# A change to a kernel

A Trainium2 kernel in Tile for eight cores. Each change is traced through the code before it is run; then its result is given, and at the end why.

## The inputs

From the reference program:

~~~python
D_MODEL = 1024
BATCH = 1
SEQ = 256
DEPTH = 1
DEC_BATCH = 1
DEC_SEQ = 1024
PAST_LEN = 128
N_META = 16
ATTN_WIDTH = D_MODEL // 2
POOL_WIDTH = D_MODEL // 2
MIX_WIDTH = ATTN_WIDTH + POOL_WIDTH
N_ATTN_HEADS = 4
ATTN_DV = ATTN_WIDTH // N_ATTN_HEADS
ATTN_DQK = ATTN_DV // 2
QK_COLS = N_ATTN_HEADS * 2 * ATTN_DQK
POOL_WINDOWS = (2, 4, 8, 16)
N_POOL_GROUPS = len(POOL_WINDOWS)
POOL_GROUP = POOL_WIDTH // N_POOL_GROUPS
IN_COLS = 2 * QK_COLS + ATTN_WIDTH + POOL_WIDTH
D_FF = 2816
N_BUCKETS = 32
MAX_DISTANCE = 128
Q_BLOCK = 128
EPS = 1e-6
kernel_name = "hymba_diffattn_pool_macaron_encoder"
_drawn_inputs = setup_float32
def setup_float32(seed: int = 0) -> dict:
    key = jax.random.key(0)
    ks = jax.random.split(key, 32)
    f32 = jnp.float32
    def nrm(k, shape, scale):
        return jax.random.normal(k, shape, f32) * scale
    def gain(k, shape):
        return 1.0 + 0.02 * jax.random.normal(k, shape, f32)
    return {
        "x_prompt": nrm(ks[0], (BATCH, SEQ, D_MODEL), 1.0),
        "x_sample": nrm(ks[1], (DEC_BATCH, DEC_SEQ, D_MODEL), 1.0),
        "meta_tokens": nrm(ks[2], (N_META, D_MODEL), 1.0),
        "rel_bias_table": nrm(ks[3], (N_BUCKETS, N_ATTN_HEADS), 0.5),
        "norm_ffn1": gain(ks[4], (DEPTH, D_MODEL)),
        "ffn1_w_gate": nrm(ks[5], (DEPTH, D_MODEL, D_FF), D_MODEL ** -0.5),
        "ffn1_w_up": nrm(ks[6], (DEPTH, D_MODEL, D_FF), D_MODEL ** -0.5),
        "ffn1_w_down": nrm(ks[7], (DEPTH, D_FF, D_MODEL), D_FF ** -0.5),
        "norm_mix": gain(ks[8], (DEPTH, D_MODEL)),
        "w_in": nrm(ks[9], (DEPTH, D_MODEL, IN_COLS), D_MODEL ** -0.5),
        "lambda_q1": nrm(ks[10], (DEPTH, ATTN_DQK), 0.1),
        "lambda_k1": nrm(ks[11], (DEPTH, ATTN_DQK), 0.1),
        "lambda_q2": nrm(ks[12], (DEPTH, ATTN_DQK), 0.1),
        "lambda_k2": nrm(ks[13], (DEPTH, ATTN_DQK), 0.1),
        "subln_gain": gain(ks[14], (DEPTH, ATTN_DV)),
        "pool_w": nrm(ks[15], (DEPTH, N_POOL_GROUPS, POOL_GROUP, POOL_GROUP), POOL_GROUP ** -0.5),
        "pool_scale": 1.0 + 0.1 * jax.random.normal(ks[16], (DEPTH, POOL_WIDTH), f32),
        "w_out": nrm(ks[17], (DEPTH, MIX_WIDTH, D_MODEL), MIX_WIDTH ** -0.5),
        "norm_ffn2": gain(ks[18], (DEPTH, D_MODEL)),
        "ffn2_w_gate": nrm(ks[19], (DEPTH, D_MODEL, D_FF), D_MODEL ** -0.5),
        "ffn2_w_up": nrm(ks[20], (DEPTH, D_MODEL, D_FF), D_MODEL ** -0.5),
        "ffn2_w_down": nrm(ks[21], (DEPTH, D_FF, D_MODEL), D_FF ** -0.5),
        "norm_final": gain(ks[22], (D_MODEL,)),
    }
def setup_float32(seed=0):
    import zlib
    import numpy as np
    out = dict(_drawn_inputs(seed))
    spreads = {}
    factors = {'norm_ffn1': 5.617,
     'norm_mix': 2.991,
     'lambda_q1': 200.0,
     'subln_gain': 119.135,
     'norm_ffn2': 25.93,
     'norm_final': 22.502,
     'lambda_q2': 64.0,
     'lambda_k2': 33.496,
     'pool_scale': 7.147}
    for name, (base, spread) in spreads.items():
        noise = np.random.default_rng([zlib.crc32(name.encode()), seed]).standard_normal(out[name].shape)
        drawn = base * np.exp(spread * noise) if base else spread * noise
        out[name] = __import__('jax').numpy.asarray(drawn.astype(out[name].dtype))
    for name, factor in factors.items():
        out[name] = (out[name] * factor).astype(out[name].dtype)
    return out
def setup_inputs():
    return {k: jnp.asarray(v).astype(jnp.bfloat16) for k, v in setup_float32(0).items()}
~~~

## The kernel

This version passes the check below. Parts that the changes do not touch are left out, as marked.

~~~python
import math
import numpy as np
import concourse.bass as bass
import concourse.tile as tile
from concourse import mybir
from concourse.replica_groups import get_hbm_peer
BF = mybir.dt.bfloat16
FH = mybir.dt.float16
F32 = mybir.dt.float32
AF = mybir.ActivationFunctionType
ALU = mybir.AluOpType
PSUM = bass.MemoryType.PSUM
CORES8 = ("core_a", "core_b", "hbm")
GROUPS = [list(range(8))]
EPS = 1e-6
LNEXP = "natural_log_exp_and_others"
SILU = "silu_and_others"
NR = 162
NQ = 160
NLINE = 2304
MSCALE = 2.0 ** -6
def input_shard_spec():
    return {
        "x_sample": (None, ("core_a", "core_b"), None),
        "x_prompt": (None, ("core_a", "core_b"), None),
        "meta_tokens": (("core_a", "core_b"), None),
        "ffn1_w_gate": (None, None, "hbm"),
        "ffn1_w_up": (None, None, "hbm"),
        "ffn1_w_down": (None, "hbm", None),
    }
def _bucket(rel):
    ret = np.where(rel > 0, 16, 0)
    n = np.abs(rel)
    nf = np.maximum(n, 1).astype(np.float32)
    large = 8 + (np.log(nf / np.float32(8)) / np.float32(math.log(16.0)) * np.float32(8)).astype(np.int32)
    large = np.minimum(large, 15)
    return ret + np.where(n < 8, n, large)
def _onehot():
    rel = np.arange(NLINE) - 1039
    b = _bucket(rel)
    return (b[None, :] == np.arange(32)[:, None]).astype(np.float32)
def _counts():
    out = np.zeros((8, 4, NQ), np.float32)
    for r in range(8):
        for g, w in enumerate((2, 4, 8, 16)):
            for base, n, length, lo in ((16 + 128 * r, 128, 1040, 0), (16 + 32 * r, 32, 272, 128)):
                pos = base + np.arange(n)
                c = np.clip(pos + w // 2, 0, length) - np.clip(pos - w // 2, 0, length)
                out[r, g, lo:lo + n] = 1.0 / c
    return out.reshape(8, 4 * NQ)
def kernel(tc, ins, outs):
    nc = tc.nc
    act, dve, pe, pool, sp = nc.scalar, nc.vector, nc.tensor, nc.gpsimd, nc.sync
    DOWN = 0.5 / MSCALE
    with tc.tile_pool(name="const", bufs=1) as cp, tc.tile_pool(name="gu", bufs=8) as gup, tc.tile_pool(
        name="dn", bufs=4
    ) as dnp, tc.tile_pool(name="work", bufs=1) as wk, tc.tile_pool(name="rot", bufs=2) as rot, tc.tile_pool(
        name="psO", bufs=2, space=PSUM
    ) as pO, tc.tile_pool(name="psS", bufs=2, space=PSUM) as pS, tc.tile_pool(name="psA", bufs=2, space=PSUM) as pA:
        def bank(pool_):
            return pool_.tile([128, 512], F32, name="bk", tag="t")
        def quads(pool_):
            return pool_.tile([128, 4, 128], F32, name="bk4", tag="t")
        def two():
            return pS.tile([128, 2, 512], F32, name="bk2", tag="t")
        ms_cm = tc.manual_schedule(engines={mybir.EngineType.PE, mybir.EngineType.DVE, mybir.EngineType.Activation, mybir.EngineType.Pool})
        ms_cm.__enter__()
        xs = wk.tile([128, 2, 1024], BF, name="xs", tag="hall")
        xp = wk.tile([68, 1024], BF, name="xp", tag="xp0")
        vecs = cp.tile([38, 128], BF, name="vecs")
# ... lines 71 to 76 left out
        def load_w(nm, c, n=256):
            t = gup.tile([128, 8, 256], BF, name="w", tag="w")
            ld = sp.dma_start(out=t[:, :, 0:n], in_=ins[nm][0].rearrange("(k p) f -> p k f", p=128)[:, :, c * 256:c * 256 + n])
            return t, ld
        def load_gu(pref, c, n=256):
            return [load_w(pref + nm, c, n) for nm in ("_w_gate", "_w_up")]
        def load_dn2(c):
            t = dnp.tile([128, 22, 256], BF, name="wd", tag="wd")
            ld = sp.dma_start(out=t[:], in_=ins["ffn2_w_down"][0].rearrange("(f p) d -> p f d", p=128)[:, :, c * 256:(c + 1) * 256])
            return t, ld
        gu1 = [load_gu("ffn1", c) for c in range(4)]
        idb = cp.tile([128, 128], BF, name="idb")
# ... lines 89 to 93 left out
        idr = cp.tile([128, 128], FH, name="idr")
        pool.memset(idr[:], 1.0)
        pool.affine_select(out=idr[:], in_=idr[:], pattern=[[1, 128]], compare_op=ALU.is_equal, fill=0.0, base=-127, channel_multiplier=1)
        ones = cp.tile([128, 128], BF, name="ones")
        dve.memset(ones[:], 1.0)
        onef = cp.tile([1, 1], F32, name="onef")
        dve.memset(onef[:], 1.0)
        epsc = cp.tile([128, 1], F32, name="epsc")
# ... lines 102 to 105 left out
        tab = cp.tile([32, 4], BF, name="tab")
        pool.dma_start(out=tab[:], in_=ins["rel_bias_table"][:, :])
        oh = wk.tile([32, 1472], BF, name="oh", tag="recv")
        pool.dma_start(out=oh[:, 0:1168], in_=oneh[:, bass.ds(pid * (-128) + 896, 1168)])
        pool.dma_start(out=oh[:, 1168:1472], in_=oneh[:, bass.ds(pid * (-32) + 992, 304)])
        vec2 = cp.tile([30, 128], BF, name="vec2")
# ... lines 112 to 116 left out
        lamv = cp.tile([128, 4, 64], BF, name="lamv")
        for i, nm in enumerate(("lambda_q1", "lambda_k1", "lambda_q2", "lambda_k2")):
            pool.dma_start(out=lamv[:, i, :], in_=ins[nm][:, :].to_broadcast([128, 64]))
        rc = cp.tile([128, 4, NQ], F32, name="rc")
        pool.dma_start(out=rc[:].rearrange("p g t -> p (g t)"), in_=cnts[bass.ds(pid, 1), :].to_broadcast([128, 4 * NQ]))
        pw = cp.tile([128, 4, 128], BF, name="pw")
        pool.dma_start(out=pw[:], in_=ins["pool_w"][0].rearrange("g c d -> c g d"))
        psc = cp.tile([128, 512], BF, name="psc")
        pool.dma_start(out=psc[:], in_=ins["pool_scale"][:, :].to_broadcast([128, 512]))
        pws = cp.tile([128, 4, 128], FH, name="pws")
        gv = cp.tile([128, 38], F32, name="gv")
        gs8 = cp.tile([128, 1], F32, name="gs8")
        def rms_scale(pss, n, name, scaled=True):
            lg = wk.tile([128, n], F32, name="lg" + name, tag="rm")
            act.activation(lg[:], pss, AF.Ln, bias=epsc[:], scale=1.0 / 1024)
            rs = wk.tile([128, n], F32, name="rs" + name, tag="rs")
            ex = act.activation(rs[:], lg[:], AF.Exp, scale=-0.5)
            if not scaled:
                return rs, None, ex
            rm = wk.tile([128, n], F32, name="rm" + name, tag="rm")
            dve.tensor_scalar(out=rm[:], in0=rs[:], scalar1=MSCALE, scalar2=None, op0=ALU.mult)
            return rs, rm, ex
        def ffn_up(src, n, chunks, stats, emit_m, fp, ko=range(8)):
# ... lines 140 to 142 left out
            for (wg, wu), cols in chunks:
                for j in range(cols // 128):
# ... lines 145 to 150 left out
                    t1 = fp.tile([128, n], F32, name="t1")
                    t2 = fp.tile([128, n], F32, name="t2")
                    sg = fp.tile([128, n], F32, name="sg")
# ... lines 154 to 161 left out
        xT = wk.tile([128, 8, 2, NR], BF, name="xT", tag="big0")
        xg = wk.tile([128, 8, N2], FH, name="xg", tag="big1")
        sqx = wk.tile([128, 8, N2], BF, name="sqx", tag="h1")
        m = wk.tile([128, 11, 2, NR], FH, name="m", tag="m")
# ... lines 166 to 171 left out
        f1_cm = tc.tile_pool(name="f1", bufs=2)
        f1 = f1_cm.__enter__()
        if True:
# ... lines 175 to 187 left out
            def stats1():
                pt, k0, k1 = pts.pop()
                act.activation(xT[:, k0:k1], pt[:, 0:k1 - k0], AF.Copy)
                pss = bank(pA)[:, 0:N2]
                for k in range(8):
                    pe.matmul(pss, lhsT=ones[:], rhs=sqx[:, k, :], start=k == 0, stop=k == 7)
                rs, rm, ex = rms_scale(pss, N2, "1")
                act.preload_act_table_set(SILU)
                return rs, rm
            def side_vecs():
                pv2 = two()[:, 0, :].bitcast(BF)
                pe.transpose(pv2[:, 0:29], vec2[0:29, :], idb[0:29, 0:29])
                dve.tensor_copy(gv[:, 8:37], pv2[:, 0:29])
                dve.tensor_scalar(out=gs8[:], in0=gv[:, GS:GS + 1], scalar1=0.8, scalar2=None, op0=ALU.mult)
            lsb = wk.tile([4, 1472], BF, name="lsb", tag="hall")
            lineS = nc.dram_tensor("bias_line_s", [4, 1168], BF)
            lineP = nc.dram_tensor("bias_line_p", [4, 304], BF)
            def side_line():
                for i in range(0, 1472, 1024):
                    n = min(1024, 1472 - i)
                    pl = two()
                    for j in range(0, n, 512):
                        nn = min(512, n - j)
                        pe.matmul(pl[0:4, j // 512, 0:nn], lhsT=tab[:], rhs=oh[:, i + j:i + j + nn], start=True, stop=True)
                    dve.tensor_copy(lsb[:, i:i + n], pl[0:4].rearrange("p b j -> p (b j)")[:, 0:n])
                pool.dma_start(out=lineS[:, :], in_=lsb[:, 0:1168])
                pool.dma_start(out=lineP[:, :], in_=lsb[:, 1168:1472])
            Wr = cp.tile([128, 4, 1040], BF, name="Wr")
            Wpr = cp.tile([128, 272], BF, name="Wpr")
            coef = cp.tile([128, 2], F32, name="coef")
            epso = cp.tile([128, 1], F32, name="epso")
            def lambda_work():
                lp = cp.tile([128, 2, 64], F32, name="lp")
                lsum = cp.tile([128, 2], F32, name="lsum")
                lam = cp.tile([128, 3], F32, name="lam")
                dve.tensor_tensor(out=lp[:], in0=lamv[:, 0::2, :], in1=lamv[:, 1::2, :], op=ALU.mult)
                dve.tensor_reduce(out=lsum[:], in_=lp[:], axis=mybir.AxisListType.X, op=ALU.add)
                le = cp.tile([128, 2], F32, name="le")
# ... lines 226 to 232 left out
                dve.scalar_tensor_tensor(out=epso[:], in0=coef[:, 0:1], scalar=EPS, in1=coef[:, 0:1], op0=ALU.mult, op1=ALU.mult)
            dn1, dn2 = [], []
            win, wvp = {}, []
            def load_wvp(i):
                t = dnp.tile([128, 8, 512], BF, name="wvp", tag="wd")
                wvp.append(t)
                return sp.dma_start(out=t[:], in_=ins["w_in"][0].rearrange("(k p) f -> p k f", p=128)[:, :, i * 512:(i + 1) * 512])
            def chunks1():
                for c in range(6):
                    if c < 4:
                        yield gu1[c], 256
                    else:
                        yield gu1[c], 256 if c < 5 else 128
                    if c == 0:
                        for pt, k0, k1 in pts:
                            act.activation(xT[:, k0:k1], pt[:, 0:k1 - k0], AF.Copy)
                        for i in range(2):
                            t = dnp.tile([128, 11, 512], BF, name="wd1", tag="wd")
                            sp.dma_start(out=t[:], in_=ins["ffn1_w_down"][0].rearrange("(f p) d -> p f d", p=128)[:, :, i * 512:(i + 1) * 512])
                            dn1.append(t)
                        gu1.append(load_gu("ffn1", 4))
                    if c == 2:
                        side_vecs()
                    if c == 3:
                        side_line()
                    if c == 1:
                        gu1.append(load_gu("ffn1", 5, 128))
                    if c >= 2:
                        for i in {2: (2, 3), 3: (0, 1)}.get(c, ()):
# ... lines 262 to 264 left out
            def emit_m1(f, t2, sg):
                for i, off in ((0, par_d * NR), (1, NR - par_d * NR)):
                    dve.tensor_tensor(out=m[:, f, i, :], in0=t2[:, bass.ds(off, NR)], in1=sg[:, bass.ds(off, NR)], op=ALU.mult)
            ffn_up(xg, N2, chunks1(), stats1, emit_m1, f1)
        f1_cm.__exit__(None, None, None)
        h1 = wk.tile([128, 8, NR], F32, name="h1", tag="h1")
        ug = wk.tile([128, 8, NR], FH, name="ug", tag="ug")
        xch = wk.tile([128, 8, NR], F32, name="xch", tag="xch")
        recv = wk.tile([128, 8, NR], F32, name="recv", tag="recv")
        r2 = wk.tile([128, 8, NR], F32, name="r2", tag="h2")
        with tc.collective(replica_groups=GROUPS, shared_outs=[recv[:]], sems=4, alternate_barrier_sems=True) as cc:
            for d in range(8):
                ps = bank((pA, pO)[d % 2])[:, 0:NR]
                for f in range(11):
                    pe.matmul(ps, lhsT=dn1[d // 4][:, f, d % 4 * 128:d % 4 * 128 + 128], rhs=m[:, f, 1, :], start=f == 0, stop=f == 10)
                xc = act.activation(xch[:, d, :], ps, AF.Copy, scale=DOWN)
                if d == 3:
                    xcp = xc
# ... lines 283 to 293 left out
        for i in range(4):
            sl = slice(2 * i, 2 * i + 2)
            radds.append(pool.tensor_tensor(out=r2[:, sl, :], in0=recv[:, sl, :], in1=xT[:, sl, bass.ds(par_p, 1), :].squeeze(2), op=ALU.add))
        pss = bank(pA)[:, 0:NR]
        sq_prev = None
        for d in range(8):
            ps = bank(pO)[:, 0:NR]
            for f in range(11):
                pe.matmul(ps, lhsT=dn1[d // 4][:, f, d % 4 * 128:d % 4 * 128 + 128], rhs=m[:, f, 0, :], start=f == 0, stop=f == 10)
            dve.scalar_tensor_tensor(out=h1[:, d, :], in0=ps, scalar=DOWN, in1=r2[:, d, :], op0=ALU.mult, op1=ALU.add)
            dve.tensor_scalar(out=ug[:, d, :], in0=h1[:, d, :], scalar1=gv[:, G2 + d:G2 + d + 1], scalar2=None, op0=ALU.mult)
            sq = rot.tile([128, NR], BF, name="sqh")
            act.activation(sq[:], h1[:, d, :], AF.Square)
            if sq_prev is not None:
                pe.matmul(pss, lhsT=ones[:], rhs=sq_prev[:], start=d == 1, stop=False)
            sq_prev = sq
        def hold(ld, ins_):
            tc.add_manual_dep(ld.ins, ins_.ins.name, mybir.DependencyInfo(mybir.DependencyClass.Sync, mybir.DependencyReason.DATA), reason="prefetch behind the exchange")
        hold(sp.dma_start(out=Wr[:], in_=bass.AP(lineS, 0, [[1, 128], [1168, 4], [1, 1040]])), xcp)
        for b in range(4):
            hold(sp.dma_start(out=Wpr[32 * b:32 * b + 32, :], in_=bass.AP(lineP, (3 - b) * 304, [[1, 32], [1, 272]])), xcp)
        hold(load_wvp(3), xc)
        def load_wo(j):
            t = dnp.tile([128, 8, 512], BF, name="wo", tag="wd")
            wo.append(t)
            return sp.dma_start(out=t[:], in_=ins["w_out"][0].rearrange("(k p) f -> p k f", p=128)[:, :, j * 512:(j + 1) * 512])
        wo, gu2 = [], []
        def prefetch(c, after):
            gu2.append(load_gu("ffn2", c))
            for _, ld in gu2[c]:
                hold(ld, after)
        prefetch(0, xc)
        hold(load_wo(0), xc)
        kT = [wk.tile([128, 2, 128], FH, name=f"kT{i}") for i in range(2)]
        kpT = wk.tile([128, 4, 34], FH, name="kpT")
        qT = wk.tile([128, 4, NQ], FH, name="qT")
        vsp = wk.tile([128, 2, 512], FH, name="vsp", tag="xp0")
        vs, vp = vsp[:, 0, :], vsp[0:34, 1, :]
        pT = wk.tile([128, 4, NR], FH, name="pT")
        hsrc = wk.tile([128, 4, 34], FH, name="hsrc")
        kall = wk.tile([128, 2, 8, 2, 128], FH, name="kall", tag="big0")
        kpall = wk.tile([128, 8, 4, 34], FH, name="kpall", tag="m")
        vall = wk.tile([128, 8, 512], FH, name="vall", tag="big1")
        vpt = wk.tile([128, 2, 512], FH, name="vpt", tag="xp1")
        vma = wk.tile([16, 512], FH, name="vma")
        hall = wk.tile([128, 10, 4, 34], FH, name="hall", tag="hall")
        dve.memset(hall[:, 9], 0.0)
        cx_cm = tc.collective(replica_groups=GROUPS, shared_outs=[kall[:], kpall[:], vall[:], vpt[:], vma[:], hall[:, 1:9]], sems=8)
        cx = cx_cm.__enter__()
        def gather(i, dst, src, pat):
            cx.remote_dma_broadcast_einops(dst, src, remote_sem=cx.sems[i], repeat=pat)
            cx.wait_inc(cx.sems[i], 16, acquire=[dst])
        def proj(ps, i, n):
            for k in range(8):
                pe.matmul(ps, lhsT=win[i // 2][:, k, i % 2 * 128:i % 2 * 128 + 128], rhs=ug[:, k, 0:n], start=k == 0, stop=k == 7)
        kb = [two() for _ in range(2)]
        ph = [kb[h // 2][:, h % 2, 0:NR] for h in range(4)]
        for k in range(7):
            for h in range(4):
                pe.matmul(ph[h], lhsT=win[2 + h // 2][:, k, h % 2 * 128:h % 2 * 128 + 128], rhs=ug[:, k, :], start=k == 0, stop=False)
            if k == 3:
                pe.matmul(pss, lhsT=ones[:], rhs=sq_prev[:], start=False, stop=True)
        rs2, _, _ = rms_scale(pss, NR, "2", False)
        for h in range(4):
            pe.matmul(ph[h], lhsT=win[2 + h // 2][:, 7, h % 2 * 128:h % 2 * 128 + 128], rhs=ug[:, 7, :], start=False, stop=True)
        for i in range(2):
            dve.tensor_tensor(out=kpT[:, 2 * i:2 * i + 2, :], in0=kb[i][:, :, 128:NR], in1=rs2[:, 128:NR].unsqueeze(1).to_broadcast([128, 2, 34]), op=ALU.mult)
        gather(0, kpall[:], kpT[:], "R p h t -> S p R h t")
        for i in range(2):
            dve.tensor_tensor(out=kT[i][:], in0=kb[i][:, :, 0:128], in1=rs2[:, 0:128].unsqueeze(1).to_broadcast([128, 2, 128]), op=ALU.mult)
            gather(1 + i, kall[:, i], kT[i][:], "R p h t -> S p R h t")
        pc = bank(pA)
        rsc = wk.tile([128, 2], F32, name="rsc")
        for h in range(4):
            pk = bank(pO)
            proj(pk[:, 0:NQ], h, NQ)
            dve.scalar_tensor_tensor(out=qT[:, h, ::-1], in0=pk[:, 0:NQ], scalar=0.125, in1=rs2[:, 0:NQ], op0=ALU.mult, op1=ALU.mult)
            if h == 0:
                pe.matmul(pc[:, 0:1], lhsT=rs2[0:1, 0:128], rhs=onef[:], start=True, stop=True)
                pe.matmul(pc[0:34, 1:2], lhsT=rs2[0:1, 128:NR], rhs=onef[:], start=True, stop=True)
                rcp = dve.tensor_copy(rsc[:, 0:1], pc[:, 0:1])
                dve.tensor_copy(rsc[0:34, 1:2], pc[0:34, 1:2])
        hold(load_wo(1), rcp)
        def project_v(n, c0):
            pvv = bank(pA)
            for k in range(8):
                pe.matmul(pvv[0:n, :], lhsT=ug[:, k, c0:c0 + n], rhs=wvp[0][:, k, :], start=k == 0, stop=k == 7)
            return pvv
        def send_v(i, pvv):
            t, n = ((vs, 128), (vp, 34))[i]
            act.activation(t[0:n, :], pvv[0:n, :], AF.Copy, scale=rsc[0:n, i:i + 1])
            if i == 0:
                gather(6, vall[:], vs, "R p f -> S p R f")
                return
            for j in range(2):
                gather(3 + j, vpt[:, j, :], vp[16 * j:16 * j + 16, :], "R p f -> S (R p) f")
            gather(5, vma[:], vp[32:34, :], "R p f -> S (R p) f")
        mix = wk.tile([128, 8, NQ], FH, name="mix")
        pooled = wk.tile([128, 4, NQ], FH, name="pooled")
        h2 = wk.tile([128, 8, NQ], F32, name="h2", tag="h2")
        xg2 = wk.tile([128, 8, NQ], FH, name="xg2", tag="ug")
        sq2 = wk.tile([128, 8, NQ], BF, name="sq2", tag="xch2")
        gated = []
        with tc.tile_pool(name="att", bufs=2) as at:
            Lm = at.tile([128, 2, 4, 16], F32, name="Lm", bufs=1)
            mmin = at.tile([128, 2, 4], F32, name="mmin", bufs=1)
            class Item:
                def __init__(self, h):
                    self.h, self.P, self.S = h, [None, None], [None, None]
                    self.s = at.tile([128, 2], F32, name="s")
                def mm(self, cs=range(2)):
                    if self.h is None:
                        S = two()
                        self.S = [S, S]
                        for c in range(2):
                            r = slice(64 * c, 64 * c + 64)
                            for h in range(4):
                                b = 32 * (3 - h)
                                pe.matmul(S[b:b + 32, c, 16:272].rearrange("p (r j) -> p r j", r=8), lhsT=qT[r, h, 0:32], rhs=kpall[r, :, h, 0:32], start=True, stop=True, tile_position=(64 * c, b))
                                pe.matmul(S[b:b + 32, c, 0:16], lhsT=qT[r, h, 0:32], rhs=kpall[r, :, h, 32:34], start=True, stop=True, tile_position=(64 * c, b))
                        for h in range(4):
                            for c in range(2):
                                r = slice(64 * c, 64 * c + 64)
                                pe.matmul(S[:, c, 288 + 16 * h:304 + 16 * h], lhsT=qT[r, h, 32:160], rhs=kpall[r, :, h, 32:34], start=True, stop=True)
                        return
                    for c in cs:
                        r = slice(64 * c, 64 * c + 64)
                        self.S[c] = two()
                        for b in range(2):
                            pe.matmul(self.S[c][:, b, :].rearrange("p (r j) -> p r j", r=4), lhsT=qT[r, self.h, 32:160], rhs=kall[r, self.h // 2, 4 * b:4 * b + 4, self.h % 2, :], start=True, stop=True)
                def soft(self, c):
                    S, h = self.S[c], self.h
                    L = at.tile([128, 1040], F32, name="L")
                    mm = at.tile([128, 2], F32, name="mm")
                    self.P[c] = at.tile([128, 1040], FH, name=f"P{c}")
                    if h is None:
                        if c == 0:
                            for i in range(2):
                                dve.scalar_tensor_tensor(out=Lm[:, i], in0=S[:, i, 288:352].rearrange("p (h j) -> p h j", h=4), scalar=-1.0, in1=Wr[:, :, 0:16], op0=ALU.mult, op1=ALU.subtract)
                            dve.tensor_reduce(out=mmin[:], in_=Lm[:], axis=mybir.AxisListType.X, op=ALU.min)
                        dve.tensor_tensor_reduce(out=L[:, 0:272], in0=S[:, c, 0:272], in1=Wpr[:], scale=-1.0, scalar=3.0e38, op0=ALU.add, op1=ALU.min, accum_out=mm[:, 0:1])
                        sc = at.tile([128, 2], F32, name="sc")
                        P = self.P[c]
                        act.activation(P[:, 0:256].rearrange("p (j r q) -> p r j q", j=2, r=8), L[:, 16:272].rearrange("p (r j q) -> p r j q", j=2, r=8), AF.Exp, bias=mm[:, 0:1], scale=-1.0, accum_out=sc[:, 0:1])
                        act.activation(P[:, 256:272], L[:, 0:16], AF.Exp, bias=mm[:, 0:1], scale=-1.0, accum_out=sc[:, 1:2])
                        self.sc = getattr(self, "sc", []) + [sc]
                        return
                    dve.tensor_copy(L[:, 0:16], Lm[:, c, h, :])
                    dve.tensor_tensor_reduce(out=L[:, 16:1040], in0=S[:].rearrange("p b j -> p (b j)"), in1=Wr[:, h, 16:1040], scale=-1.0, scalar=mmin[:, c, h:h + 1], op0=ALU.add, op1=ALU.min, accum_out=mm[:, 1:2])
                    act.activation(self.P[c][:], L[:], AF.Exp, bias=mm[:, 1:2], scale=-1.0, accum_out=self.s[:, c:c + 1])
                def diags(self):
                    if self.h is None:
                        for c in range(2):
                            dve.tensor_tensor(out=self.s[:, c:c + 1], in0=self.sc[c][:, 0:1], in1=self.sc[c][:, 1:2], op=ALU.add)
                    self.dg = []
                    al = at.tile([128, 2], F32, name="al")
                    dve.reciprocal(out=al[:], in_=self.s[:])
                    for c in range(2):
                        t = at.tile([128, 128], FH, name=f"dg{c}")
                        dve.tensor_scalar(out=t[:], in0=idr[:], scalar1=al[:, c:c + 1], scalar2=coef[:, c:c + 1], op0=ALU.mult, op1=ALU.mult)
                        self.dg.append(t)
                def turn(self, grp):
                    if grp == 0:
                        self.aT = at.tile([128, 9, 128], FH, name="aT")
                    groups = [[(0, 128), (128, 128), (256, 16)], [], []] if self.h is None else [
                        [(16 + 128 * i, 128) for i in range(4)], [(16 + 128 * i, 128) for i in range(4, 8)], [(0, 16)]]
                    bl = groups[grp]
                    if not bl:
                        return
                    b0 = 4 * grp
                    if grp == 2:
                        self.po = quads(pO)
                        pa = self.po[:, 2:3]
                    else:
                        pa = (getattr(self, "pa0", None) if grp == 0 else None) or quads(pA)
                    for i, (lo, n) in enumerate(bl):
                        for c in range(2):
                            pe.matmul(pa[0:n, i, :], lhsT=self.P[c][:, lo:lo + n], rhs=self.dg[c][:], start=c == 0, stop=c == 1)
                    full = sum(1 for _, n in bl if n == 128)
                    for i0, i1, n in ((0, full, 128), (full, len(bl), 16)):
                        if i1 > i0:
                            src, dst = pa[0:n, i0:i1, :], self.aT[0:n, b0 + i0:b0 + i1, :]
                            if grp == 1:
                                self.evac1 = lambda src=src, dst=dst: dve.tensor_copy(dst, src)
                            else:
                                act.activation(dst, src, AF.Copy)
                def values(self):
                    if self.h is None:
                        self.po = quads(pO)
                    po = self.po
                    first = None
                    if self.h is None:
                        for h in range(4):
                            for j in range(2):
                                i = pe.matmul(po[:, 0, 32 * h:32 * h + 32], lhsT=vpt[:, j, h * 128:(h + 1) * 128], rhs=self.aT[:, j, 32 * h:32 * h + 32], start=j == 0, stop=False)
                                first = first or i
                            pe.matmul(po[:, 0, 32 * h:32 * h + 32], lhsT=vma[:, h * 128:(h + 1) * 128], rhs=self.aT[0:16, 2, 32 * h:32 * h + 32], start=False, stop=True)
                    else:
                        h = self.h
                        for b in range(8):
                            pe.matmul(po[:, 0, :], lhsT=vall[:, b, h * 128:(h + 1) * 128], rhs=self.aT[:, b, :], start=b == 0, stop=False)
                        pe.matmul(po[:, 0, :], lhsT=vma[:, h * 128:(h + 1) * 128], rhs=self.aT[0:16, 8, :], start=False, stop=True)
                    return first
                def keep(self, n):
                    self.pa0 = quads(pA)
                    for _ in range(n):
                        pe.matmul(self.pa0[:, 0, :], lhsT=ones[:], rhs=ones[:], start=True, stop=True)
                def square(self):
                    self.sq = at.tile([128, 128], BF, name="sqo")
                    act.activation(self.sq[:], self.po[:, 0, :], AF.Square)
                def norm(self):
                    pe.matmul(self.po[:, 1, :], lhsT=ones[:], rhs=self.sq[:], start=True, stop=True)
                def scale(self):
                    lg = at.tile([128, 128], F32, name="lgo")
                    act.activation(lg[:], self.po[:, 1, :], AF.Ln, bias=epso[:], scale=1.0 / 128)
                    self.rs = at.tile([128, 128], F32, name="rso")
                    act.activation(self.rs[:], lg[:], AF.Exp, scale=-0.5)
                def mixed(self):
                    po, rs = self.po, self.rs
                    if self.h is None:
                        dst, a, b = mix[:, 0:4, 128:160], po[:, 0, :].rearrange("p (h i) -> p h i", h=4), rs[:].rearrange("p (h i) -> p h i", h=4)
                    else:
                        dst, a, b = mix[:, self.h, 0:128], po[:, 0, :], rs[:]
                    dve.scalar_tensor_tensor(out=dst, in0=a, scalar=gs8[:], in1=b, op0=ALU.mult, op1=ALU.mult)
            pks = []
            def pool_projection():
                pks.extend([bank(pO)[:, 0:3 * NR].rearrange("p (g t) -> p g t", g=3), bank(pA)[:, 0:NR].unsqueeze(1)])
                for g in range(4):
                    for k in range(8):
                        pe.matmul(pks[g // 3][:, g % 3, :], lhsT=wvp[1][:, k, g * 128:(g + 1) * 128], rhs=ug[:, k, :], start=k == 0, stop=k == 7)
            def pool_send():
                dve.tensor_tensor(out=pT[:, 0:3, :], in0=pks[0], in1=rs2[:].unsqueeze(1).to_broadcast([128, 3, NR]), op=ALU.mult)
                dve.tensor_tensor(out=pT[:, 3:4, :], in0=pks[1], in1=rs2[:].unsqueeze(1), op=ALU.mult)
                for a, b in ((0, 0), (8, 120), (16, 128), (24, 152)):
                    pool.tensor_copy(hsrc[:, :, a:a + 8], pT[:, :, b:b + 8])
                pool.tensor_copy(hsrc[:, :, 32:34], pT[:, :, 160:162])
                gather(7, hall[:, 1:9], hsrc[:], "R p g t -> S p R g t")
                cx_cm.__exit__(None, None, None)
            def pool_branch():
                st = wk.tile([128, 4, 192], F32, name="st", tag="xch")
                pool.tensor_copy(st[:, :, 8:136], pT[:, :, 0:128])
                pool.tensor_copy(st[:, :, 152:184], pT[:, :, 128:160])
                pool.tensor_copy(hall[:, 0, :, 8:16].rearrange("p g (r m) -> p g r m", r=4), hall[:, 5:9, :, 32:34].rearrange("p r g m -> p g r m"))
                pool.tensor_copy(hall[:, 0, :, 24:32], hall[:, 0, :, 8:16])
                for a, d, b in ((0, 0, 8), (136, 2, 0), (144, 0, 24), (184, 2, 16)):
                    pool.tensor_copy(st[:, :, a:a + 8], hall[:, bass.ds(pid + d, 1), :, b:b + 8].squeeze(1))
                cs, width = st, 192
                for g, w in enumerate((2, 4, 8, 16)):
                    half = w // 2
                    nw = width - half
                    nx = wk.tile([128, 4, 192], F32, name=f"pl{g}", tag=("recv", "pl1")[g % 2])
                    pool.tensor_tensor(out=nx[:, g:4, 0:nw], in0=cs[:, g:4, 0:nw], in1=cs[:, g:4, half:half + nw], op=ALU.add)
                    cs, width = nx, nw
                    tmp = wk.tile([128, NQ], F32, name="ptmp")
                    pool.tensor_tensor(out=tmp[:, 0:128], in0=nx[:, g, 8 - half:136 - half], in1=rc[:, g, 0:128], op=ALU.mult)
                    pool.tensor_tensor(out=tmp[:, 128:160], in0=nx[:, g, 152 - half:184 - half], in1=rc[:, g, 128:160], op=ALU.mult)
                    pool.tensor_tensor(out=pooled[:, g, :], in0=tmp[:], in1=pT[:, g, 0:NQ], op=ALU.subtract)
            def pool_mix():
                for b in range(2):
                    pg = quads(pA)
                    for i in range(2):
                        pe.matmul(pg[:, 2 * i:2 * i + 2, :].rearrange("p a b -> p (a b)")[:, 0:NQ], lhsT=pws[:, 2 * b + i, :], rhs=pooled[:, 2 * b + i, :], start=True, stop=True)
                    act.activation(mix[:, 4 + 2 * b:6 + 2 * b, :], pg[:].rearrange("p (i a) b -> p i (a b)", i=2)[:, :, 0:NQ], AF.Copy)
            acc = {}
            def w_out(ks, ds, first, last):
                for d in ds:
                    for k in ks:
                        pe.matmul(acc[d], lhsT=wo[d // 4][:, k, d % 4 * 128:d % 4 * 128 + 128], rhs=mix[:, k, :], start=first and k == ks[0], stop=last and k == ks[-1])
            def add(src, d, n, base):
                dve.tensor_tensor(out=h2[:, d:d + n, :], in0=src, in1=base[:, d:d + n, 0:NQ], op=ALU.add)
            items = [Item(None)] + [Item(h) for h in range(4)]
            ALLBUT3 = (4, 5, 6, 7, 0, 1, 2)
            items[0].mm()
            items[1].mm((0,))
            pvp = project_v(34, 128)
            items[0].soft(0)
            items[0].soft(1)
            send_v(1, pvp)
            items[1].mm((1,))
            pvs = project_v(128, 0)
            items[1].soft(0)
            send_v(0, pvs)
            items[0].diags()
            items[0].turn(0)
            items[2].mm((0,))
            items[1].soft(1)
            pool_projection()
            items[2].mm((1,))
            first = items[0].values()
            items[0].square()
            items[1].keep(4)
            prefetch(1, first)
            prefetch(2, first)
            for j in range(2):
                dn2.append(load_dn2(j))
                hold(dn2[j][1], first)
            prefetch(3, first)
            for i in range(1, 5):
                prev, cur = items[i - 1], items[i]
                nxt = items[i + 1] if i < 4 else None
                if nxt:
                    nxt.soft(0)
                cur.diags()
                if i == 1:
                    pool_send()
                if i < 3:
                    items[i + 2].mm((0,))
                prev.norm()
                if i == 4:
                    prev.scale()
                    prev.mixed()
                cur.turn(0)
                cur.turn(1)
                if i < 4:
                    prev.scale()
                cur.turn(2)
                if nxt:
                    nxt.soft(1)
                if i < 3:
                    items[i + 2].mm((1,))
                if i == 1:
                    pool_branch()
                if i == 3:
                    pool_mix()
                cur.evac1()
                if i == 4:
                    w_out((0, 1), range(4), False, False)
                    late = bank(pO)
                    acc[5] = late[:, 0:NQ]
                    w_out(ALLBUT3, (5,), True, True)
                cur.values()
                cur.square()
                if i < 4:
                    prev.mixed()
                if i < 3:
                    nxt.keep(6)
                if i == 3:
                    accs = [two() for _ in range(2)]
                    acc.update({d: accs[d // 2][:, d % 2, 0:NQ] for d in range(4)})
                    w_out((4, 5, 6, 7), range(4), True, False)
            w_out((2,), range(4), False, False)
            cur.norm()
            acc[4] = late[:, NQ:2 * NQ]
            acc[6], acc[7] = bank(pA)[:, 0:NQ], bank(pA)[:, 0:NQ]
            w_out(ALLBUT3, (4, 6, 7), True, False)
            cur.scale()
            add(acc[5], 5, 1, h1)
            cur.mixed()
            def finish(d, n=2):
                act.activation(xg2[:, d, :], h2[:, d, :], AF.Copy, scale=gv[:, G3 + d:G3 + d + 1])
                pool.tensor_scalar(out=xg2[:, d + 1, :], in0=h2[:, d + 1, :], scalar1=gv[:, G3 + d + 1:G3 + d + 2], scalar2=None, op0=ALU.mult)
                act.activation(sq2[:, d:d + n, :], h2[:, d:d + n, :], AF.Square)
            w_out((3,), (4,), False, True)
            acc[5] = late[:, 2 * NQ:3 * NQ]
            w_out((3,), (5,), True, True)
            w_out((3,), (0, 1, 2, 3, 6, 7), False, True)
            add(acc[4], 4, 1, h1)
            add(acc[5], 5, 1, h2)
            finish(4)
            for b in range(2):
                add(accs[b][:, :, 0:NQ], 2 * b, 2, h1)
                finish(2 * b)
            for d in (6, 7):
                add(acc[d], d, 1, h1)
            finish(6)
        m2 = wk.tile([128, 22, NQ], FH, name="m2", tag="m")
        HG = NQ // 2
        with tc.tile_pool(name="fin", bufs=2) as fp:
            ys = [fp.tile([HG, 1026], BF, name=f"ys{g}", bufs=1) for g in range(2)]
            ya = [wk.tile([HG, 8, 1026], BF, name=f"ya{g}", tag=f"big{g}") for g in range(2)]
# ... lines 664 to 666 left out
            def chunks2():
                for c in range(11):
                    if c + 4 < 11 and c:
                        gu2.append(load_gu("ffn2", c + 3))
                    elif c == 7:
                        gu2.append(load_gu("ffn2", 10))
                    if c in (0, 4):
                        dn2.append(load_dn2(2 + c // 4))
                    yield gu2[c], 256
            def emit_m2(f, t2, sg):
                dve.tensor_tensor(out=m2[:, f, :], in0=t2[:], in1=sg[:], op=ALU.mult)
            def stats2():
                pss = two()[:, 0, 0:NQ]
                for n, d in enumerate(KORD):
                    pe.matmul(pss, lhsT=ones[:], rhs=sq2[:, d, :], start=n == 0, stop=n == 7)
                rs3, rm3, ex = rms_scale(pss, NQ, "3")
                act.preload_act_table_set(SILU)
                return rs3, rm3
            KORD = (4, 5, 0, 1, 2, 3, 6, 7)
            ffn_up(xg2, NQ, chunks2(), stats2, emit_m2, fp, KORD)
            def back(g, d, z, sq, ssn):
# ... lines 688 to 693 left out
                if d == 7:
                    lg = rot.tile([HG, 1], F32, name="lgx")
                    act.activation(lg[:], ssn[0:HG, :], AF.Ln, bias=epsc[0:HG], scale=1.0 / 1024)
                    rs = rot.tile([HG, 1], F32, name="rsx")
                    act.activation(rs[:], lg[:], AF.Exp, scale=-0.5)
                    dve.tensor_copy(ys[g][:, 1024:1025], rs[:])
                    dve.tensor_tensor(out=ys[g][:, 1025:1026], in0=rs[:], in1=ys[g][:, 1024:1025], op=ALU.subtract)
# ... lines 701 to 705 left out
            def out_rows(g, pairs):
                t = ya[g]
                if g not in rsas:
                    rsas[g] = fp.tile([HG, 8], F32, name="rsa")
# ... lines 710 to 713 left out
                for q in pairs:
                    for r in (2 * q, 2 * q + 1):
                        if r in (3, 5, 7):
                            act.activation(t[:, r, 0:1024], t[:, r, 0:1024], AF.Copy, scale=rsa[:, r:r + 1])
                        else:
                            dve.tensor_scalar(out=t[:, r, 0:1024], in0=t[:, r, 0:1024], scalar1=rsa[:, r:r + 1], scalar2=None, op0=ALU.mult)
                    rr = slice(2 * q, 2 * q + 2)
                    if g == 0:
                        sp.dma_start(out=os_[0:80, rr, :], in_=t[:, rr, 0:1024])
                    else:
                        sp.dma_start(out=os_[80:128, rr, :], in_=t[0:48, rr, 0:1024])
                        sp.dma_start(out=op_[:, rr, :], in_=t[48:80, rr, 0:1024])
            pend = None
            for g in range(2):
                c0 = HG * g
                tails.append(two())
                ssn = tails[g][:, 1, 0:1]
                for d in range(8):
                    ps = bank((pO, pA)[d % 2])
                    for f in range(22):
                        pe.matmul(ps[:, 0:HG], lhsT=dn2[d // 2][0][:, f, d % 2 * 128:d % 2 * 128 + 128], rhs=m2[:, f, c0:c0 + HG], start=f == 0, stop=f == 21)
                    h3 = rot.tile([128, HG], F32, name="h3")
                    dve.scalar_tensor_tensor(out=h3[:], in0=ps[:, 0:HG], scalar=DOWN, in1=h2[:, d, c0:c0 + HG], op0=ALU.mult, op1=ALU.add)
                    sq = rot.tile([128, HG], BF, name="sqf")
                    act.activation(sq[:], h3[:], AF.Square)
                    z = rot.tile([128, HG], BF, name="z")
# ... lines 740 to 751 left out
~~~

## The check

Each version is built for the chip and then run in the instruction-level simulator with its race detector on. The run must end, and the outputs must be finite and agree with the reference within bounds. A version can fail by a data race, a semaphore race, a deadlock, NaN or inf, wrong values, a read of memory that it has not written, or a refusal by the build. The simulator fills memory that was never written with NaN and refuses most reads of bytes that still belong to an earlier tile. Tile gives a tile its slot at its first write; tiles of one tag take their slots in the order in which the code first writes them, while other ready work may be reordered; a deadlock over slots is found when the kernel is built. The race detector takes semaphore waits and drains, with what follows from them, as order. Queue order serves between TensorE's matmuls and transposes, except in the row-tile case below; on another engine it does not order a compute instruction's write after an earlier compute instruction's read, whatever the distance. It also counts as data races, when nothing orders them, two engines on one PSUM bank and 32-partition quadrant, reads included; two matmuls from different row tiles of one tiling mode into one bank and quadrant; and two Pool instructions in which different Q7 cores both read or both write the same 16 partitions, the cores being counted from each operand's start partition. A wait on an engine's compute instruction covers its earlier compute instructions. Most reads of SBUF or PSUM bytes last written under another tensor's name are refused, padding included.

## Change 1, to the kernel above

~~~diff
--- before.py
+++ after.py
@@ -454,7 +454,7 @@
                         self.dg.append(t)
                 def turn(self, grp):
                     if grp == 0:
-                        self.aT = at.tile([128, 9, 128], FH, name="aT")
+                        self.aT = at.tile([128, 9, 128], FH, name="aT") if self.h is not None else at.tile([128, 3, 128], FH, name="aTp", bufs=1)
                     groups = [[(0, 128), (128, 128), (256, 16)], [], []] if self.h is None else [
                         [(16 + 128 * i, 128) for i in range(4)], [(16 + 128 * i, 128) for i in range(4, 8)], [(0, 16)]]
                     bl = groups[grp]
@@ -478,8 +478,6 @@
                             else:
                                 act.activation(dst, src, AF.Copy)
                 def values(self):
-                    if self.h is None:
-                        self.po = quads(pO)
                     po = self.po
                     first = None
                     if self.h is None:
@@ -491,7 +489,8 @@
                     else:
                         h = self.h
                         for b in range(8):
-                            pe.matmul(po[:, 0, :], lhsT=vall[:, b, h * 128:(h + 1) * 128], rhs=self.aT[:, b, :], start=b == 0, stop=False)
+                            i = pe.matmul(po[:, 0, :], lhsT=vall[:, b, h * 128:(h + 1) * 128], rhs=self.aT[:, b, :], start=b == 0, stop=False)
+                            first = first or i
                         pe.matmul(po[:, 0, :], lhsT=vma[:, h * 128:(h + 1) * 128], rhs=self.aT[0:16, 8, :], start=False, stop=True)
                     return first
                 def keep(self, n):
@@ -504,7 +503,7 @@
                 def norm(self):
                     pe.matmul(self.po[:, 1, :], lhsT=ones[:], rhs=self.sq[:], start=True, stop=True)
                 def scale(self):
-                    lg = at.tile([128, 128], F32, name="lgo")
+                    lg = at.tile([128, 128], F32, name="lgo", bufs=1)
                     act.activation(lg[:], self.po[:, 1, :], AF.Ln, bias=epso[:], scale=1.0 / 128)
                     self.rs = at.tile([128, 128], F32, name="rso")
                     act.activation(self.rs[:], lg[:], AF.Exp, scale=-0.5)
@@ -516,9 +515,12 @@
                         dst, a, b = mix[:, self.h, 0:128], po[:, 0, :], rs[:]
                     dve.scalar_tensor_tensor(out=dst, in0=a, scalar=gs8[:], in1=b, op0=ALU.mult, op1=ALU.mult)
             pks = []
-            def pool_projection():
-                pks.extend([bank(pO)[:, 0:3 * NR].rearrange("p (g t) -> p g t", g=3), bank(pA)[:, 0:NR].unsqueeze(1)])
-                for g in range(4):
+            def pool_projection(gs):
+                if 0 in gs:
+                    pks.append(bank(pO)[:, 0:3 * NR].rearrange("p (g t) -> p g t", g=3))
+                else:
+                    pks.append(bank(pA)[:, 0:NR].unsqueeze(1))
+                for g in gs:
                     for k in range(8):
                         pe.matmul(pks[g // 3][:, g % 3, :], lhsT=wvp[1][:, k, g * 128:(g + 1) * 128], rhs=ug[:, k, :], start=k == 0, stop=k == 7)
             def pool_send():
@@ -528,6 +530,7 @@
                     pool.tensor_copy(hsrc[:, :, a:a + 8], pT[:, :, b:b + 8])
                 pool.tensor_copy(hsrc[:, :, 32:34], pT[:, :, 160:162])
                 gather(7, hall[:, 1:9], hsrc[:], "R p g t -> S p R g t")
+            def end_exchange():
                 cx_cm.__exit__(None, None, None)
             def pool_branch():
                 st = wk.tile([128, 4, 192], F32, name="st", tag="xch")
@@ -565,72 +568,81 @@
             ALLBUT3 = (4, 5, 6, 7, 0, 1, 2)
             items[0].mm()
             items[1].mm((0,))
-            pvp = project_v(34, 128)
+            pvs = project_v(128, 0)
             items[0].soft(0)
             items[0].soft(1)
-            send_v(1, pvp)
             items[1].mm((1,))
-            pvs = project_v(128, 0)
+            send_v(0, pvs)
             items[1].soft(0)
-            send_v(0, pvs)
             items[0].diags()
+            items[2].mm((0,))
             items[0].turn(0)
-            items[2].mm((0,))
             items[1].soft(1)
-            pool_projection()
             items[2].mm((1,))
-            first = items[0].values()
-            items[0].square()
-            items[1].keep(4)
-            prefetch(1, first)
-            prefetch(2, first)
-            for j in range(2):
-                dn2.append(load_dn2(j))
-                hold(dn2[j][1], first)
-            prefetch(3, first)
+            pool_projection(range(3))
             for i in range(1, 5):
-                prev, cur = items[i - 1], items[i]
+                prev, cur = items[i - 1] if i > 1 else None, items[i]
                 nxt = items[i + 1] if i < 4 else None
                 if nxt:
                     nxt.soft(0)
                 cur.diags()
-                if i == 1:
-                    pool_send()
-                if i < 3:
-                    items[i + 2].mm((0,))
-                prev.norm()
+                if i == 2:
+                    items[4].mm((0,))
+                if prev:
+                    prev.norm()
                 if i == 4:
                     prev.scale()
                     prev.mixed()
                 cur.turn(0)
                 cur.turn(1)
-                if i < 4:
+                if 1 < i < 4:
                     prev.scale()
                 cur.turn(2)
+                if i == 1:
+                    items[3].mm((0,))
+                    pool_projection((3,))
                 if nxt:
                     nxt.soft(1)
-                if i < 3:
-                    items[i + 2].mm((1,))
-                if i == 1:
-                    pool_branch()
+                if i == 2:
+                    items[4].mm((1,))
                 if i == 3:
                     pool_mix()
                 cur.evac1()
                 if i == 4:
+                    items[0].scale()
+                    items[0].mixed()
+                    w_out((4, 5, 6, 7), (0, 1), True, False)
                     w_out((0, 1), range(4), False, False)
                     late = bank(pO)
                     acc[5] = late[:, 0:NQ]
                     w_out(ALLBUT3, (5,), True, True)
-                cur.values()
+                first = cur.values()
                 cur.square()
-                if i < 4:
+                if i == 1:
+                    items[3].mm((1,))
+                    pool_send()
+                    pvp = project_v(34, 128)
+                    send_v(1, pvp)
+                    end_exchange()
+                    pool_branch()
+                    prefetch(1, first)
+                    prefetch(2, first)
+                    for j in range(2):
+                        dn2.append(load_dn2(j))
+                        hold(dn2[j][1], first)
+                    prefetch(3, first)
+                if 1 < i < 4:
                     prev.mixed()
-                if i < 3:
+                if i == 2:
                     nxt.keep(6)
                 if i == 3:
                     accs = [two() for _ in range(2)]
                     acc.update({d: accs[d // 2][:, d % 2, 0:NQ] for d in range(4)})
-                    w_out((4, 5, 6, 7), range(4), True, False)
+                    items[0].po = accs[0][:, 0, 128:512].rearrange("p (i t) -> p i t", t=128)
+                    items[0].values()
+                    items[0].square()
+                    w_out((4, 5, 6, 7), (2, 3), True, False)
+                    items[0].norm()
             w_out((2,), range(4), False, False)
             cur.norm()
             acc[4] = late[:, NQ:2 * NQ]
@@ -670,8 +682,8 @@
                         gu2.append(load_gu("ffn2", c + 3))
                     elif c == 7:
                         gu2.append(load_gu("ffn2", 10))
-                    if c in (0, 4):
-                        dn2.append(load_dn2(2 + c // 4))
+                    if c in (0, 7):
+                        dn2.append(load_dn2(2 + c // 7))
                     yield gu2[c], 256
             def emit_m2(f, t2, sg):
                 dve.tensor_tensor(out=m2[:, f, :], in0=t2[:], in1=sg[:], op=ALU.mult)
~~~

### Trace

**Step 1. The hunks in order.**
- `turn`: `items[0]` gets its own tile `aTp`, `[128, 3, 128]` FH, `bufs=1`. The heads keep `aT`.
- `values`: `items[0]` no longer takes `quads(pO)`, so `po` must be set from outside. The head branch now returns its first matmul.
- `scale`: `lgo` goes from two buffers to one.
- `pool_projection(gs)`: split into groups 0 to 2 (a `pO` bank) and group 3 (a `pA` bank).
- `pool_send`: loses `cx_cm.__exit__`, which becomes `end_exchange`.
- Main schedule: `project_v(34, 128)`, `send_v(1, pvp)`, the sends of gathers 3, 4 and 5, the prefetches and the work of `items[0]` move. `items[0].po` becomes a view of `accs[0]`.
- `chunks2`: `load_dn2(3)` moves from c = 4 to c = 7.

**Step 2. `aTp`.** Does `items[0]` write all that it reads? Its groups are (0,128), (128,128), (256,16), so `full` is 2. The ACT copies fill `aT[0:128, 0:2, :]` and `aT[0:16, 2:3, :]`. `values` reads `aT[:, j, ...]` for j = 0, 1 and `aT[0:16, 2, ...]`. Every read byte is written. The tile has one user, so no slot turns over while it lives until i = 3.

**Step 3. `lgo`, `sqo`, `rso`.** The scale order is now 1 (i=2), 2 (i=3), 3, 0 (both i=4), 4. Each `lg` is written by Ln and read by the Exp right after it, so one buffer delays but cannot cycle. For `sqo` the squares come in the order 1, 2, 3, 0, 4. The slot of 1 passes to 3 after `norm` of 1 (early i=2), that of 2 to 0 after `norm` of 2 (early i=3), that of 0 to 4 after `norm` of 0 (end of i=3). For `rso` each slot's previous owner has run `mixed` first. No tile waits on a later one.

**Step 4. PSUM slots up to i = 1.** Could a slot wait be circular? `pS`: S of `items[0]` in X, `items[1].mm((0,))` in Y, `mm((1,))` in X after `items[0].soft(1)`, `items[2]` in Y and X after both softs of `items[1]`. At i=1 `items[3].mm((0,))` takes Y after `nxt.soft(0)`, and `mm((1,))` takes X after `nxt.soft(1)`; both precede it in the code. `pO`: `pks[0]` and then `items[1].po` fill both slots. `pks[0]` is released by `pool_send` at i=1, before the next `pO` request in `turn(2)` of i=2. `pA`: `turn(0)` and `turn(1)` of head 0 take two slots; `pks[1]` needs the first, freed by the ACT copy; `pvp` needs the second, freed by `cur.evac1()`, which stands earlier. No cycle appears here.

**Step 5. `items[0].po` on `accs[0]`.** The view is columns 128:512, three groups of 128, so the rearrange holds. `acc[0]` is columns 0:160 of the same bank, overlapping 128:160. Does a `start=True` for `acc[0]` destroy it? `w_out((4, 5, 6, 7), (2, 3), True, False)` at i=3 touches only `accs[1]`. `w_out((4, 5, 6, 7), (0, 1), True, False)` comes at i=4 after `items[0].mixed()`, the last reader of the view, and Tile orders the overlap. Each four-h `values` group finishes before the next starts, so the bank-wide bit clearing that the Trainium skill's page "PSUM — Partial Sum Buffer" describes costs nothing there. The overlap is harmless.

**Step 6. `mix`.** Is `mix[:, 0:4, 128:160]` written before `w_out` reads it? `items[0].mixed()` stands before `w_out((0, 1), range(4), ...)` at i=4, and the ALLBUT3 and (2,), (3,) calls come later. That line closes it.

**Step 7. The moved exchange of v for the prompt and the meta rows.** `send_v(1, ...)` is the only printed issuer of `gather(3 + j, vpt...)` and `gather(5, vma[:], vp[32:34, :], ...)`. Who reads `vpt` and `vma`, and when?

`vpt` is read only in the `items[0]` branch of `values`, now at i=3. The gathers stand at i=1, so that read is covered.

`vma` is read by both branches. The head branch ends in the unchanged line
`pe.matmul(po[:, 0, :], lhsT=vma[:, h * 128:(h + 1) * 128], rhs=self.aT[0:16, 8, :], start=False, stop=True)`.

Run i = 1: `cur` is `items[1]`, h = 0. `first = cur.values()` issues eight matmuls over `vall`, then the one with `lhsT=vma[:, 0:128]`. Only after it and `cur.square()` come `pvp = project_v(34, 128)` and `send_v(1, pvp)`, whose ACT copy fills `vp` and whose `gather(5, vma[:], ...)` carries `cx.wait_inc(cx.sems[5], 16, acquire=[vma])`.

Before the change, `send_v(1, pvp)` stood right after `items[0].soft(1)`, ahead of all `values`, and its wait on sem 5 protected this read. That wait now lies behind the read.

**Step 8. Can anything else have filled `vma`?** It is `wk.tile([16, 512], FH, name="vma")` under its own tag, allocated after the first FFN, and no printed line before the loop writes it. Being in `shared_outs` gives it to the exchange but puts no data in it. PE is under `manual_schedule`, so the matmul stays in front of `project_v(34, 128)` on its queue. On each core its own share of `vma` depends on that later projection: PE runs `values`, then `project_v`, then ACT writes `vp`, then the broadcast leaves. All eight cores run this same order, so a complete `vma` cannot be there when a core's head-0 matmul runs, since the core's own rows follow that matmul. All 16 rows enter the contraction, so at least two rows are certainly without data on every schedule.

The bytes read are therefore either never written or last written under another tensor's name. Never-written bytes are NaN in the simulator and other tensors' bytes are refused.

**Step 9. Side effect of the same fault.** Peers' broadcasts of `vma` may land while this core's PE reads it; nothing orders them, since the wait on sem 5 is later. That would also be a data race; the unfilled rows do not depend on relative timing.

**Step 10. Remaining places.** `gather(7)` now precedes gathers 3 to 5; each has its own semaphore, and `end_exchange()` follows all eight and precedes `pool_branch`. `wvp[0]` is needed until `project_v(34, 128)`, and the `load_dn2` reuse of its slot follows in the code. `chunks2` still yields `load_dn2(2)` at c=0 and `load_dn2(2 + 7 // 7)`, that is 3, at c=7. `gu2[10]` is still loaded at c=7. Later `pO` requests are covered: `late` needs the slot of `items[3].po`, freed by `prev.mixed()` earlier in i=4. Space changes by +768 − 512 = +256 bytes per partition, which is small; the total cannot be formed here.

**Step 11. Weighing.** The one fault is the read of `vma` at i=1 before gather 5. It is certain on every schedule, and the possible race with remote writes comes second to it. The read itself should be caught as one of unwritten or foreign bytes; if it only passes NaN along, NaN in `po` is the neighbouring outcome. The forecast is a failing run with the first complaint at that matmul.

Verdict before the run: it reads memory that it has not written, or goes out of bounds (chance of passing: 3 in 100).

### Result

The version read memory that it had not written, or went out of bounds.

~~~text
concourse.bass_interp.WorkerFailure: Worker process crashed during simulation: 2 (exit code 1), 3 (exit code 1), 6 (exit code 1), 7 (exit code 1)
Worker 2 raised RuntimeError: Attempt to read data for sbuf tensor vma_1426 (id: 120) accessed memory that's uninitialized
(The other workers' errors are in this exception's `raised`, and on stderr.)
~~~

## Trying a fix

Steps 7 and 8 found this fault. Worker 2's `vma_1426` (id 120) is the `vma` operand that head 0's `values()` reads at i=1. A repair must put `send_v(1, pvp)` before that read; after `cur.evac1()` a `pA` slot is free and the exchange stays deferred.

~~~diff
--- before.py
+++ after.py
@@ -609,4 +609,7 @@
                     pool_mix()
                 cur.evac1()
+                if i == 1:
+                    pvp = project_v(34, 128)
+                    send_v(1, pvp)
                 if i == 4:
                     items[0].scale()
@@ -622,6 +625,4 @@
                     items[3].mm((1,))
                     pool_send()
-                    pvp = project_v(34, 128)
-                    send_v(1, pvp)
                     end_exchange()
                     pool_branch()
~~~

Head 0's read of `vma` now follows gather 5's announcement in the code, so it waits for all senders. Every core sends before its own `values()`, so no core waits in a circle. `pvp` takes the `pA` slot of `turn(1)`, freed by the copy just issued, while `pks[1]` keeps the other until `pool_send`. No tile is added. The remaining risk is a race in the late part, around `items[0].po` on `accs[0]`, that the first fault hid. Chance of passing: 85 in 100.

The patched version passed the check.

The pass confirms that head 0's read of `vma` is now ordered behind its gather, and that no race, slot deadlock or wrong value was hidden behind it; the patched version was not run on a chip. The patch cures the fault and keeps the deferred exchange. On PE, `project_v(34, 128)` now precedes head 0's value matmuls.

## Why change 1 failed

The deciding rule is settled from the tools' source: the count announced by `cx.wait_inc(cx.sems[i], 16, acquire=[dst])` holds this core's later accesses of `dst`, not its earlier ones, so a read that stands earlier in the code does not wait for it. Before the change, `send_v(1, pvp)` stood right after `items[0].soft(1)`, ahead of every `values`. A chip would be harmed too, by the code's own order: the matmul would use whatever bytes lay in `vma` (not run).

The trace in hindsight. Step 7 decided the case, by setting the unchanged last line of the head branch of `values` against the moved send; step 8 made it certain through PE's fixed order. On step 8's alternative, worker 2's message calls the bytes uninitialized; the other workers' errors are not printed. Step 9's race of peers' writes with the early read is not shown by the message; in the patched version the gather stands before the reads, so they wait. Step 10's claim on the slot of `wvp[0]` rests partly on left-out loads, and nothing in the finding depends on it.

To carry over. When a change moves a gather later in a multi-core kernel, list every reader of its destination, in unchanged branches too, and check that each still follows the `wait_inc` that acquires it.
